# A change to a kernel

A Trainium2 kernel in raw Bass. Each change is traced through the code before it is run; then its result is given, and at the end why.

## The inputs

From the reference program:

~~~python
D_MODEL = 1024
BATCH = 1
SEQ = 256
DEPTH = 1
RET_HEADS = 8
RET_HEAD_DIM = 64
RET_WIDTH = RET_HEADS * RET_HEAD_DIM
RET_CHUNK = 128
MLA_HEADS = 8
MLA_NOPE_DIM = 64
MLA_ROPE_DIM = 32
MLA_V_DIM = 64
MLA_Q_RANK = 256
MLA_KV_RANK = 128
MLA_WIDTH = MLA_HEADS * MLA_V_DIM
MIX_WIDTH = RET_WIDTH + MLA_WIDTH
IN_WIDTH = 4 * RET_WIDTH + MLA_Q_RANK + MLA_KV_RANK + MLA_ROPE_DIM
D_FF = 2816
CONV_WIDTH = 3
Q_BLOCK = 128
ROPE_BASE = 10000.0
EPS = 1e-6
DEPTH_2 = 2
GRID_W = 64
CTX_LEN = 256
LN_EPS = 1e-5
HEAD_DIM = 64
N_HEADS_A = D_MODEL // (2 * HEAD_DIM)
V_DIM = 2 * HEAD_DIM
QK_W = N_HEADS_A * 2 * HEAD_DIM
V_W = N_HEADS_A * V_DIM
ATTN_OUT = V_W
ATTN_SCALE = HEAD_DIM ** -0.5
ROPE_AXIS_PAIRS = HEAD_DIM // 4
CHUNK = 128
SGU_GROUPS = 4
SGU_W = D_MODEL // 2
SGU_GC = SGU_W // SGU_GROUPS
AB_IN = 2 * QK_W + V_W + 2 * SGU_W
AB_OUT = ATTN_OUT + SGU_W
AB_SPLITS = [QK_W, 2 * QK_W, 2 * QK_W + V_W, 2 * QK_W + V_W + SGU_W]
POOL_WINDOWS = (2, 4, 8, 16)
P_HEADS = 8
def setup_inputs(seed=0):
    out = dict(first_inputs(seed))
    for name, value in second_inputs(seed + 1).items():
        if name != "x":
            out[name + "_2"] = value
    return out
def setup_inputs(seed=0):
    import zlib
    import numpy as np
    out = dict(_drawn_inputs(seed))
    spreads = {}
    factors = {'ret_gn_w': 21.324,
     'mla_q_norm_w': 8.0,
     'mla_kv_norm_w': 7.782,
     'ffn_norm_w': 3.328,
     'conv_b': 14.672,
     'ada_b_2': 2.952,
     'diff_lam_2': 5.43,
     'diff_norm_g_2': 21.4,
     'sgu_ln_g_2': 23.136,
     'sgu_ln_b_2': 47.829,
     'sgu_b_2': 7.76,
     'pool_scale_2': 4.804}
    for name, (base, spread) in spreads.items():
        noise = np.random.default_rng([zlib.crc32(name.encode()), seed]).standard_normal(out[name].shape)
        drawn = base * np.exp(spread * noise) if base else spread * noise
        out[name] = __import__('jax').numpy.asarray(drawn.astype(out[name].dtype))
    for name, factor in factors.items():
        out[name] = (out[name] * factor).astype(out[name].dtype)
    return out
~~~

## The kernel

This version passes the check below. Parts that the changes do not touch are left out, as marked.

~~~python
import math
import numpy as np
import concourse.bass as bass
# ... lines 4 to 10 stand in the diff
ACT = mybir.ActivationFunctionType
AX = mybir.AxisListType.X
SLOTS = 4
SPLITS = 3
# ... lines 15 to 20 left out
TWO_PI = 2.0 * math.pi
C1 = 6.28125
C2 = float(np.float32(np.floor((TWO_PI - C1) * 2.0 ** 20) / 2.0 ** 20))
# ... lines 24 to 29 stand in the diff
    for name, n in (("attn", 8), ("gn", 4), ("qn", 2), ("kvn", 1), ("ffn", 8), ("cw", 132), ("cb", 44),
                    ("dng", 1), ("sgb", 4), ("ps", 8), ("c", 8), ("cc", 8), ("fn", 8),
                    ("lg", 24), ("lb", 24)):
# ... lines 33 to 37 left out
T_PEER = (141, 431)
T_PIN, T_PG, T_PO, T_END = 413, 421, 423, 703
STAGE = ([(T_IN, "in"), (T_UQ, "lat"), (T_WO, "wo"), (T_UP, "up"), (T_DN, "dn"), (T_AB, "ab"), (T_ABO, "abo"),
          (T_PEER[0], "peer0"), (T_PIN, "pool"), (T_PEER[1], "peer1")])
# ... lines 42 to 44 left out
    def mark(self, *events, by=1):
        self.n += by
        for e in events:
            self.when[e] = self.n
        return self.sem, by
    def at(self, event):
        return self.sem, self.when[event] if self.strict else self.when.get(event, 1)
    def now(self):
        return self.sem, max(self.n, 1)
class Tally:
# ... lines 55 to 58 left out
    memset = iota = affine_select = dma_start = indirect_dma_start = wait_ge = then_inc = _nothing
def ada_plan():
# ... lines 61 to 64 left out
    for stage, n, k in room:
        here = plan[(stage, n)] = []
        for _ in range(k):
            if due is not None:
# ... lines 69 to 75 left out
    assert step == 96 and due is None
    return plan
ADA_PLAN = ada_plan()
# ... lines 79 to 84 stand in the diff
    def __init__(self, nc, A, out):
        self.nc, self.A, self.out = nc, A, out
        self.lines = {}
# ... lines 88 to 90 left out
        self.ring = f("ring", [128, SLOTS, 1024])
        self.spl = f("spl", [128, SPLITS, 2, 1024], F32R)
        self.hT = f("hT", [128, 2, 8, 256], F32R)
        self.ident = f("ident", [128, 128])
        self.iot = f("iot", [128, 128])
        self.ones = f("ones", [128, 128])
        self.cols = f("cols", [128, 288])
# ... lines 98 to 105 stand in the diff
        a = self.overlay
        self.xr = a("xr", 0, [128, 2, 1024])
        self.aring = a("aring", 2048, [128, ASLOTS, 1024])
# ... lines 109 to 157 left out
        self.S = a("S", 0, [128, 128, 256])
# ... lines 159 to 164 left out
        self.idx = a("idx", 30976, [128, 16, 16])
        self.idu = a("idu", 31232, [128, 16, 16], U32)
        self.bv = a("bv", 31488, [128, 8, 16])
# ... lines 168 to 179 stand in the diff
        self.mR = a("mR", 20480, [128, 2, 8, 256], F32R)
        self.ln = {}
        for key, at in (("abo", 30720), ("peer0", 2048), ("pool", 13312), ("peer1", 2048)):
            self.ln[key] = [a(f"{n}_{key}", at + i * 1024, [128, w]) for i, (n, w) in
# ... lines 184 to 186 left out
        self.src = self.weight_tiles()
        self.smat = 0
# ... lines 189 to 197 left out
        self.lst, self.lag, self.lnb = s(24), s(4), s(2)
        self.zs = s(8)
        self.ld = [self.line(f"ring{i}_loaded") for i in range(SLOTS)]
# ... lines 201 to 207 stand in the diff
        self.ada_pe = self.line("ada_pe")
        self.ada_act = self.line("ada_act")
# ... lines 210 to 216 stand in the diff
    def overlay(self, name, word, shape, dt=F32):
        return self.nc.alloc_sbuf_tensor_at(name, shape, dt, offset=self.base + 4 * (self.arena + word))
# ... lines 219 to 225 stand in the diff
            self.lines[name] = Line(self.nc.alloc_semaphore(f"s_{name}"))
        return self.lines[name]
    def stage(self, name):
        return self.line(f"{name}_pe"), self.line(f"{name}_act"), self.line(f"{name}_dve")
    def begin(self):
# ... lines 231 to 236 stand in the diff
        return self.spl[:, n % SPLITS, 0, :], self.spl[:, n % SPLITS, 1, :]
    def wcol(self, name, i=0):
        return self.cols[:, COLS[name] + i:COLS[name] + i + 1]
    def cols8(self, name, i=0):
        return self.cols[:, COLS[name] + 8 * i:COLS[name] + 8 * i + 8]
    def weight_tiles(self):
        A = self.A
        src = [A["w_in"][n] for n in range(20)]
        src += [A["w_uq"][k * 128:(k + 1) * 128, :] for k in range(2)]
        src.append(A["w_ukv"])
        src += [A["w_out"][n] for n in range(8)]
        for f in range(22):
            src += [A["w_up"][f], A["w_up"][f + 22]]
        src += [A["w_down"][k * 128:(k + 1) * 128, :] for k in range(22)]
        src += [A["ab_in"][(n + 24) % 32] for n in range(32)]
        src += [A["ab_out"][n] for n in range(12)]
        for l in range(2):
            if l:
                src += [A["pool_in"][n] for n in range(8)]
                src += [A["pool_grp"][n] for n in range(2)]
                src += [A["pool_out"][n] for n in range(8)]
            src += [A["peer_wq"][l, n] for n in range(16)]
            src += [A["peer_u"][l, n] for n in range(128)]
            src += [A["peer_v"][l, n] for n in range(128)]
        assert len(src) == T_END
        return src
# ... lines 263 to 272 left out
def pe_fold(q, P, slot):
    b = P.ps[7]
    for kind, i in ADA_PLAN[slot]:
        if kind != "fold":
            continue
# ... lines 278 to 292 left out
                q.matmul(b[:, 7:8], P.acc[:, z, 896:1024], P.ones[:, 0:1], start=True, stop=True).then_inc(
                    *P.ada_pe.mark(("cols", i, z), ("fold", i)))
# ... lines 295 to 301 stand in the diff
    q.wait_ge(*P.set_pool.at("ones"))
    for c in range(5):
# ... lines 304 to 320 left out
def pe_latents(q, P):
    ipe, iact, idve = P.stage("in")
    pe, act, dve = P.stage("lat")
    q.wait_ge(*P.set_pool.at("ident"))
# ... lines 325 to 337 left out
    for tb in range(2):
# ... lines 339 to 346 left out
    for i, (lo, hi) in enumerate(((0, 480), (480, 768))):
        for tb in range(2):
            o = P.ps[2 * i + tb][:, 0:hi - lo]
# ... lines 350 to 353 left out
            mm3(q, o, cut(both(cT), lambda v: v[:, 0, tb * 128:(tb + 1) * 128]), cut(s0, lambda v: v[:, lo:hi]),
                True, False)
            t = mm3(q, o, cut(both(cT), lambda v: v[:, 1, tb * 128:(tb + 1) * 128]), cut(s1, lambda v: v[:, lo:hi]),
# ... lines 357 to 361 left out
        for tb in range(2):
# ... lines 363 to 367 left out
def pe_retention(q, P):
# ... lines 369 to 383 left out
    for h in range(8):
# ... lines 385 to 388 left out
        c = slice(h * 64, h * 64 + 64)
# ... lines 390 to 396 left out
def pe_mla(q, P):
# ... lines 398 to 426 left out
    for h in range(10):
# ... lines 428 to 446 left out
        if h >= 2:
            g = h - 2
            s = P.sT[:, g % 2, :]
            c = slice(g * 64, g * 64 + 64)
# ... lines 451 to 457 left out
def pe_turns(q, P, pe, done, banks, nk, src, *first):
    nb = len(banks)
    for g0 in range(0, nk, 2 * nb):
        for tb in range(2):
            for k in range(g0, min(g0 + 2 * nb, nk)):
# ... lines 463 to 468 left out
                if k % 4 == 0 or k == g0:
                    q.wait_ge(*src(k, tb)[1])
                o = k % 2 * 256 + tb * 128
                t = q.transpose(b[:, o:o + 128], src(k, tb)[0], P.ident[:, :])
                if tb and k % 2:
                    t.then_inc(*pe.mark(("turn", k // 2)))
def pe_wo(q, P):
# ... lines 476 to 480 left out
    for c in range(2):
        for p in range(4):
            n = T_WO + 4 * c + p
            sl = pe_take(q, P, n)
            for ks in range(2):
                k = 2 * p + ks
                if c == 0:
                    q.wait_ge(*dve.at(("lo", k)))
# ... lines 489 to 499 left out
def pe_up(q, P):
    wpe, wact, wdve = P.stage("wo")
    pe, act, dve = P.stage("up")
    before = max(i for s in ADA_PLAN if s[0] in ("in", "ret", "mla", "wo") for kind, i in ADA_PLAN[s] if kind == "fold")
# ... lines 504 to 506 left out
    for f in range(22):
        b = P.ps[f % 4]
        for part in range(2):
# ... lines 510 to 518 left out
            for k in range(8):
                if f == 0 and part == 0:
                    q.wait_ge(*dve.at(("lo", k)))
# ... lines 522 to 532 left out
        for tb in range(2):
# ... lines 534 to 544 left out
def pe_ab(q, P):
# ... lines 546 to 551 left out
    for i, c in enumerate(AB_CHUNK):
        ctx = c in (2, 3, 4, 5)
        bb = (0, 1, 2, 3) if i % 2 == 0 else (4, 5, 6, 7)
        for p in range(4):
            n = T_AB + 4 * i + p
            sl = pe_take(q, P, n)
            for ks in range(2):
                k = 2 * p + ks
                for z in range(2 if ctx else 1):
                    if z and i == 4:
                        q.wait_ge(*dve.at(("cR", k)))
                    elif i == 0:
                        q.wait_ge(*dve.at(("lo", k)))
# ... lines 565 to 573 left out
    for tb in range(2):
# ... lines 575 to 597 left out
def pe_diff(q, P):
    bpe, bact, bdve = P.stage("ab")
    pe, act, dve = P.stage("da")
    for name, banks, src, col, fin in (("QT", (2, 3), P.Q, 0, "q"), ("KTc", (4, 5), P.KC, 0, None),
                                       ("KT", (6, 7), P.K, 0, "k")):
        done = dve if name == "KTc" else act
        for g in range(4):
# ... lines 605 to 613 left out
            for kk in (2 * g, 2 * g + 1):
                for tb in range(2):
# ... lines 616 to 620 left out
                    t = q.transpose(b[:, o:o + 128], src[:, tb, kk * 128:(kk + 1) * 128], P.ident[:, :])
            t.then_inc(*pe.mark((name, g)))
    def scores(n):
        h, tb = n // 2, n % 2
# ... lines 625 to 662 left out
def pe_abo(q, P):
    apE, aact, adve = P.stage("da")
    bdve = P.stage("ab")[2]
    pe, act, dve = P.stage("abo")
    def src(k, tb):
        return (P.MB[:, tb, k * 128:(k + 1) * 128],
                adve.at(("head", tb, k // 4 * 4)) if k < 8 else bdve.at(("gated", tb)))
    pe_turns(q, P, pe, lambda k: act.at(("turn", k)), (0, 1, 2, 3), 12, src,
             aact.at(("x", 14, 0)), aact.at(("x", 14, 1)), aact.at(("x", 15, 0)), aact.at(("x", 15, 1)))
    for c in range(2):
        for p in range(6):
            n = T_ABO + 6 * c + p
            sl = pe_take(q, P, n)
            for ks in range(2):
                k = 2 * p + ks
                if c == 0:
                    q.wait_ge(*dve.at(("lo", k)))
# ... lines 680 to 690 left out
def pe_pool(q, P):
    vpe, vact, vdve = P.stage("peer0")
    pe, act, dve = P.stage("pool")
    pe_turns(q, P, pe, None, (0, 1, 2, 3), 8,
             lambda k, tb: (P.xr[:, tb, k * 128:(k + 1) * 128], ln_out(vact, vdve, tb, k // 4)),
             vdve.at("gates1"), vact.at(("gelu", 63)), vact.at(("gelu", 62)), vdve.at("gates1"))
    for c in range(2):
        for p in range(4):
            n = T_PIN + 4 * c + p
            sl = pe_take(q, P, n)
            for ks in range(2):
                k = 2 * p + ks
                if c == 0:
                    q.wait_ge(*dve.at(("lo", k)))
# ... lines 705 to 722 left out
        for tb in range(2):
# ... lines 724 to 760 left out
def act_hi(q, P, n):
    while P.hi_next <= min(n, T_END - 1):
        m = P.hi_next
        w = P.src[m].shape[1]
        q.wait_ge(*P.ld[m % SLOTS].at(m))
        if m >= SPLITS:
            q.wait_ge(*P.used(m - SPLITS))
        q.activation(P.spl[:, m % SPLITS, 0, 0:w], P.ring[:, m % SLOTS, 0:w], ACT.Copy).then_inc(*P.hi.mark(m))
        P.hi_next += 1
def act_gates(q, P, slot):
    for kind, i in ADA_PLAN[slot]:
        l, qn = ADA_TASK[i if kind == "fold" else 0]
        if kind != "fold" or qn not in (2, 5):
            continue
# ... lines 775 to 784 left out
def act_row(q, P, name, dst, r, w=1024):
    q.dma_start(dst, P.A["rows"][r:r + 1, 0:w].to_broadcast([128, w])).then_inc(
        *P.line(f"{name}_loaded").mark(name, by=16))
def act_ln_rows(q, P, key, l, j):
    gb, lg, lb, yy = P.ln[key]
    r = 2 * l + j
    q.wait_ge(*P.line(f"gate{r}_stored").at("row"))
    q.dma_start(gb[:, :], P.gsc[r:r + 1, :].to_broadcast([128, 1024])).then_inc(
        *P.line(f"{key}_gb_loaded").mark(f"{key}_gb", by=16))
    act_row(q, P, f"{key}_lg", lg[:, :], 1 + 2 * r)
    act_row(q, P, f"{key}_lb", lb[:, :], 2 + 2 * r)
def act_in(q, P):
    A = P.A
# ... lines 798 to 803 left out
    act_hi(q, P, 1)
# ... lines 805 to 808 left out
    act_hi(q, P, 2)
# ... lines 810 to 813 left out
    q.wait_ge(*P.set_dve.at("eps"))
    q.activation(P.cs[:, 0, :, :], kk, ACT.Sin, scale=-1.0, bias=P.eps1[:, 2:3]).then_inc(*act.mark("cos"))
    for n in range(20):
        c = n // 4
        act_hi(q, P, n + 2)
# ... lines 819 to 836 left out
def act_latents(q, P):
    ipe, iact, idve = P.stage("in")
    pe, act, dve = P.stage("lat")
    act_hi(q, P, T_UKV)
# ... lines 841 to 847 left out
        for tb in range(2):
# ... lines 849 to 854 left out
    for i, (lo, hi) in enumerate(((0, 480), (480, 768))):
        for tb in range(2):
            q.wait_ge(*pe.at(("mq", i, tb)))
            q.activation(P.mq[:, tb, lo // 96:hi // 96, :].rearrange("p h d -> p (h d)"),
                         P.ps[2 * i + tb][:, 0:hi - lo], ACT.Copy, scale=P.rs2[:, tb:tb + 1]).then_inc(
# ... lines 860 to 862 left out
        for tb in range(2):
# ... lines 864 to 867 left out
    act_hi(q, P, T_WO + 2)
# ... lines 869 to 873 left out
    for tb in range(2):
# ... lines 875 to 878 left out
    for tb in range(2):
# ... lines 880 to 911 left out
def act_wo(q, P):
    mdve = P.stage("mla")[2]
    pe, act, dve = P.stage("wo")
    for k in range(8):
        if k % 2 == 0:
            q.wait_ge(*pe.at(("turn", k // 2)))
        if k >= 4:
            q.wait_ge(*dve.at(("lo", k - 4)))
# ... lines 920 to 925 left out
    for c in range(2):
        for p in range(4):
            act_hi(q, P, T_WO + 4 * c + p + 2)
            act_gates(q, P, ("wo", 4 * c + p))
        for tb in range(2):
# ... lines 931 to 938 left out
def act_consts_ab(q, P):
    A = P.A
# ... lines 941 to 949 left out
def act_up(q, P):
# ... lines 951 to 954 left out
        q.activation(half(P.hn, 0, c), half(P.xr, 0, c), ACT.Copy, scale=P.rs4[:, 0:1]).then_inc(
            *act.mark(("hn", 0, c)))
# ... lines 957 to 963 left out
    for f in range(22):
        for part in range(2):
            act_hi(q, P, T_UP + 2 * f + part + 2)
# ... lines 967 to 977 left out
def act_down(q, P):
    pe, act, dve = P.stage("dn")
    for k in range(22):
        act_hi(q, P, T_DN + k + 2)
# ... lines 982 to 985 left out
    for tb in range(2):
# ... lines 987 to 994 left out
        q.activation(half(P.xr, 0, c), half(P.xr, 0, c), ACT.Copy, scale=P.rs5[:, 0:1]).then_inc(
            *act.mark(("xn", 0, c)))
# ... lines 997 to 1002 left out
def act_ab(q, P):
# ... lines 1004 to 1007 left out
    for i, c in enumerate(AB_CHUNK):
        bb = 0 if i % 2 == 0 else 4
        for p in range(4):
            act_hi(q, P, T_AB + 4 * i + p + 2)
        if i == 0:
            q.wait_ge(*dact.at(("sq", 1, 1)))
        for tb in range(2):
# ... lines 1015 to 1031 left out
def act_diff(q, P):
# ... lines 1033 to 1035 left out
    act_ln_rows(q, P, "abo", 0, 0)
# ... lines 1037 to 1069 left out
def act_ln(q, P, key, act, dve):
    gb, lg, lb, yf = P.ln[key]
    yy = yf[:, :].rearrange("p (t n) -> p t n", t=2)
    for tb in range(2):
# ... lines 1074 to 1082 left out
def act_abo(q, P):
    pe, act, dve = P.stage("abo")
    for k in range(12):
        if k % 2 == 0:
            q.wait_ge(*pe.at(("turn", k // 2)))
        if k >= 4:
            q.wait_ge(*dve.at(("lo", k - 4)))
# ... lines 1090 to 1097 left out
    for n in range(12):
        act_hi(q, P, T_ABO + n + 2)
    act_ln(q, P, "abo", act, dve)
def act_peer(q, P, l):
    T = T_PEER[l]
    before = P.stage(("abo", "pool")[l])
    pe, act, dve = P.stage(f"peer{l}")
    key = ("abo", "pool")[l]
    tmp = P.ln[key][3][:, :].rearrange("p (a n) -> p a n", a=4)
# ... lines 1107 to 1109 left out
    q.wait_ge(*dve.at(("lo", 7)))
# ... lines 1111 to 1113 left out
    for f in range(16):
        act_hi(q, P, T + f + 2)
# ... lines 1116 to 1120 left out
        for tb in range(2):
# ... lines 1122 to 1126 left out
    for p in range(32):
        act_u(q, P, l, p)
        if p % 16 == 12:
            q.wait_ge(*dve.at(("gtop", p // 16)))
# ... lines 1131 to 1136 stand in the diff
    for j in range(128):
        if j < 62 or 64 <= j < 126:
            act_ws(q, P, l, j + 2)
        act_hi(q, P, T + 144 + j + 2)
# ... lines 1141 to 1146 left out
def act_u(q, P, l, p):
    T = T_PEER[l] + 16
    pe, act, dve = P.stage(f"peer{l}")
    act_hi(q, P, T + 2 * p + 3)
# ... lines 1151 to 1153 left out
    elif p == 32:
        q.wait_ge(*dve.at(("route", 1)))
    q.activation(P.S[:, 2 * p:2 * p + 2, :].rearrange("p j t -> p (j t)"), P.ps[1 + p % 2][:, :],
                 ACT.Gelu_apprx_tanh).then_inc(*act.mark(("gelu", p)))
def act_ws(q, P, l, j):
    pe, act, dve = P.stage(f"peer{l}")
    if j % 64 == 0:
        q.wait_ge(*dve.at(("gm", j // 64, 31)))
    if j >= 3:
        q.wait_ge(*pe.at(("v", j - 3)))
    q.activation(P.Ws[:, j % 3, 0, :], P.S[:, j, :], ACT.Copy).then_inc(*act.mark(("ws", j)))
def act_pool(q, P):
    vpe, vact, vdve = P.stage("peer0")
# ... lines 1167 to 1170 left out
    tmp = P.ln["peer0"][3][:, :].rearrange("p (a n) -> p a n", a=4)
    act_turned(q, pe, act, P.ps, tmp, P.adc[:, 1, 1, :], P.adc[:, 1, 0, :])
    for c in range(2):
        for p in range(4):
            act_hi(q, P, T_PIN + 4 * c + p + 2)
        for tb in range(2):
            q.wait_ge(*pe.at(("k", c, 7, tb)))
            q.activation(half(P.pp, tb, c), P.ps[4 + 2 * c + tb][:, :], ACT.Copy).then_inc(*act.mark(("pp", c, tb)))
    for g in range(4):
# ... lines 1180 to 1184 left out
        if g % 2:
            act_hi(q, P, T_PG + g // 2 + 2)
    for n in range(8):
        act_hi(q, P, T_PO + n + 2)
# ... lines 1189 to 1203 left out
def hilo(q, L, dst, k, x, *event):
    q.tensor_copy(dst[:, 0, k, :], x).then_inc(*L.mark())
    q.wait_ge(*L.now())
    q.tensor_tensor(dst[:, 1, k, :], x, dst[:, 0, k, :].bitcast(F32), ALU.subtract).then_inc(*L.mark(*event))
# ... lines 1208 to 1234 left out
def dve_rope(q, L, dst, x, hf, cosA, sinA, scr, event):
    heads = x.shape[1]
    cb = bc(cosA.unsqueeze(1), [128, heads, hf])
    sb = bc(sinA.unsqueeze(1), [128, heads, hf])
# ... lines 1239 to 1246 left out
    q.tensor_tensor(dst[:, :, 0:hf], t1, t2, ALU.subtract).then_inc(*L.mark())
# ... lines 1248 to 1258 left out
    q.wait_ge(*act.at("sd" + name))
    q.reciprocal(rs, rs).then_inc(*L.mark("rs" + name))
def dve_in(q, P):
# ... lines 1262 to 1267 stand in the diff
            q.wait_ge(*P.line(f"xT{k // 4}_loaded").at("xT"))
        q.tensor_scalar(P.xTf[:, k, :], P.xTf[:, k, :], P.wcol("attn", k), None, ALU.mult).then_inc(*dve.mark())
# ... lines 1270 to 1276 left out
    for tb in range(2):
# ... lines 1278 to 1282 left out
    q.tensor_scalar(kk, kk, MAGIC, None, ALU.subtract).then_inc(*dve.mark())
# ... lines 1284 to 1317 left out
        for tb in range(2):
# ... lines 1319 to 1322 left out
def dve_retention(q, P):
# ... lines 1324 to 1333 left out
    def ropes(tb):
# ... lines 1335 to 1344 left out
        q.tensor_copy(P.mk[:, tb, :, 64:96], bc(kpe, [128, 8, 32])).then_inc(*dve.mark(("mkr", tb)))
# ... lines 1346 to 1352 left out
def dve_mla(q, P):
# ... lines 1354 to 1362 left out
    for h in range(10):
# ... lines 1364 to 1376 left out
        for tb in range(2):
# ... lines 1378 to 1380 left out
            if h == 1:
# ... lines 1382 to 1386 left out
                q.tensor_tensor(v, v, bc(m.unsqueeze(2), [128, 8, 64]), ALU.subtract).then_inc(
# ... lines 1388 to 1393 left out
            elif h == 3:
# ... lines 1395 to 1397 left out
                q.tensor_tensor(v, v, bc(w.unsqueeze(2), [128, 8, 64]), ALU.mult).then_inc(*dve.mark())
# ... lines 1399 to 1408 left out
    for tb in range(2):
        q.tensor_tensor(P.mixed[:, tb, 512:1024].rearrange("p (h d) -> p h d", d=64),
                        P.ps[tb][:, :].rearrange("p (h d) -> p h d", d=64), bc(r3[:, :, tb:tb + 1], [128, 8, 64]),
                        ALU.mult).then_inc(*dve.mark(("mix", "m", tb)))
def dve_wo(q, P):
    pe, act, dve = P.stage("wo")
    for k in range(8):
        q.wait_ge(*act.at(("turn", k)))
        hilo(q, dve, P.hT, k, P.tmpR[:, k // 2 % 2, k % 2 * 256:k % 2 * 256 + 256], ("lo", k))
# ... lines 1418 to 1421 left out
        for tb in range(2):
# ... lines 1423 to 1426 left out
def dve_up(q, P):
# ... lines 1428 to 1433 left out
    for k in range(8):
        q.wait_ge(*act.at(("turn", k)))
        hilo(q, dve, P.hT, k, P.tmpf[:, k // 2, k % 2 * 256:k % 2 * 256 + 256], ("lo", k))
# ... lines 1437 to 1461 left out
    for tb in range(2):
# ... lines 1463 to 1481 left out
def dve_ab(q, P):
    pe, act, dve = P.stage("ab")
    dve_folds(q, P, dve)
    for k in range(8):
        q.wait_ge(*act.at(("turn", k)))
        hilo(q, dve, P.hT, k, P.tmpb[:, k // 2, k % 2 * 256:k % 2 * 256 + 256], ("lo", k))
    q.wait_ge(*P.line("fnr_loaded").at("fnr"))
    for tb in range(2):
# ... lines 1490 to 1524 left out
    q.tensor_tensor(P.lam, P.lm[:, 3:4], P.lm[:, 2:3], ALU.subtract).then_inc(*dve.mark())
    q.wait_ge(*dve.now())
    q.tensor_scalar(P.lam, P.lam, LAM_INIT, None, ALU.subtract).then_inc(*dve.mark("lam"))
    for tb in range(2):
# ... lines 1529 to 1534 left out
def dve_gate_norm(q, P, pe, act, dve):
    q.wait_ge(*P.line("slg_loaded").at("slg"))
    q.wait_ge(*P.line("slb_loaded").at("slb"))
    for tb in range(2):
# ... lines 1539 to 1545 left out
    for tb in range(2):
# ... lines 1547 to 1550 left out
        q.tensor_scalar(o, o, ag[:, 0:1], ag[:, 1:2], ALU.subtract, ALU.mult).then_inc(*dve.mark())
# ... lines 1552 to 1555 left out
def dve_diff(q, P):
# ... lines 1557 to 1579 left out
    def head_rms(h0):
# ... lines 1581 to 1586 left out
        c = slice(h0 * 128, h0 * 128 + 512)
        for tb in range(2):
            q.tensor_tensor(P.MB[:, tb, c].rearrange("p (h d) -> p h d", d=128),
                            P.Q[:, tb, c].rearrange("p (h d) -> p h d", d=128),
                            bc(hr[:, tb, h0:h0 + 4].unsqueeze(2), [128, 4, 128]), ALU.mult).then_inc(
# ... lines 1592 to 1608 left out
def dve_ln(q, P, key, pe, act, dve):
    gb, lg, lb, yf = P.ln[key]
    yy = yf[:, :].rearrange("p (t n) -> p t n", t=2)
    b0 = lambda tb, c: P.ps[4 + 2 * tb + c][:, :]
    q.wait_ge(*P.line(f"{key}_gb_loaded").at(f"{key}_gb"))
    for tb in range(2):
# ... lines 1615 to 1631 left out
        if tb:
            q.tensor_scalar(half(P.xr, 1, 0), o[0], ag[:, 0:1], ag[:, 1:2], ALU.subtract, ALU.mult).then_inc(
# ... lines 1634 to 1636 left out
def dve_abo(q, P):
    bdve = P.stage("ab")[2]
    pe, act, dve = P.stage("abo")
    q.tensor_scalar(P.dg, P.wcol("dng"), 1.0 - LAM_INIT, None, ALU.mult).then_inc(*dve.mark("dg"))
    for k in range(12):
        q.wait_ge(*act.at(("turn", k)))
        hilo(q, dve, P.MT, k, P.tmpm[:, k // 2 % 2, k % 2 * 256:k % 2 * 256 + 256], ("lo", k))
    dve_ln(q, P, "abo", pe, act, dve)
def dve_weighted(q, P, key, pe, dve):
    gb, lg, lb, yy = P.ln[key]
    q.wait_ge(*P.line(f"{key}_lg_loaded").at(f"{key}_lg"))
    q.wait_ge(*P.line(f"{key}_lb_loaded").at(f"{key}_lb"))
    for tb in range(2):
        for c in range(2):
            x = half(P.xr, tb, c)
            q.tensor_tensor(x, x, lg[:, c * 512:(c + 1) * 512], ALU.mult).then_inc(*dve.mark(("xg", tb, c)))
    for tb in range(2):
        for c in range(2):
            x = half(P.xr, tb, c)
            q.wait_ge(*dve.at(("xg", tb, c)))
            q.tensor_tensor(x, x, lb[:, c * 512:(c + 1) * 512], ALU.add).then_inc(*dve.mark(("xw", tb, c)))
def dve_modulated(q, P, key, pe, act, dve):
    tmp = P.ln[key][3][:, :].rearrange("p (a n) -> p a n", a=4)
# ... lines 1660 to 1684 stand in the diff
    x4 = P.idx[:, :, :].rearrange("p (h z) a -> p h z a", z=2)
    q.tensor_tensor(P.cand[:, :].rearrange("p (h a b) -> p h a b", h=8, a=16),
                    bc(v4[:, :, 0, :].unsqueeze(3), [128, 8, 16, 16]),
# ... lines 1688 to 1705 stand in the diff
    q.wait_ge(*dve.now())
    q.tensor_tensor(P.ij[:, 2, :].rearrange("p (h c) -> p h c", c=16), P.bv[:, :, :],
                    bc(P.bv[:, :, 0:1], [128, 8, 16]), ALU.subtract).then_inc(*dve.mark(("gtop", tb)))
    q.tensor_scalar(P.bqu[:, 0, :], P.bpu[:, :], 4, None, ALU.logical_shift_right).then_inc(*dve.mark())
    q.tensor_scalar(P.bqu[:, 1, :], P.bpu[:, :], 15, None, ALU.bitwise_and).then_inc(*dve.mark())
    q.wait_ge(*dve.now())
    q.tensor_copy(P.bq[:, :, :], P.bqu[:, :, :]).then_inc(*dve.mark())
# ... lines 1713 to 1723 stand in the diff
    gt = P.ij[:, 2, :].rearrange("p (h c) -> p h c", c=16)
    q.wait_ge(*act.at(("gexp", tb)))
    q.tensor_reduce(P.zs, gt, AX, ALU.add).then_inc(*dve.mark())
    q.wait_ge(*dve.now())
# ... lines 1728 to 1792 stand in the diff
def dve_pool(q, P):
# ... lines 1794 to 1799 stand in the diff
        q.wait_ge(*pe.at(("m", pair)))
        q.tensor_copy(x.rearrange("p a t -> p (a t)"), P.ps[pair % 2][:, :]).then_inc(*dve.mark(("mTf", pair)))
        q.wait_ge(*dve.now())
        q.tensor_copy(hi, x).then_inc(*dve.mark())
        q.wait_ge(*dve.now())
        q.tensor_tensor(lo, x, hi.bitcast(F32), ALU.subtract).then_inc(*dve.mark(("m_lo", pair)))
# ... lines 1806 to 1809 left out
def dve_out(q, P):
# ... lines 1811 to 1815 left out
    for c in range(2):
        x, w = half(P.xr, 1, c), slice(c * 512, (c + 1) * 512)
# ... lines 1818 to 1836 left out
def pe_peer(q, P, l):
    T = T_PEER[l]
    b4act, b4dve = P.stage(("abo", "pool")[l])[1:]
# ... lines 1840 to 1846 left out
    for f in range(16):
        n = T + f
# ... lines 1849 to 1851 left out
        for k in range(8):
            if f == 0:
                q.wait_ge(*dve.at(("lo", k)))
# ... lines 1855 to 1862 left out
        for tb in range(2):
# ... lines 1864 to 1871 left out
    for p in range(32):
        pe_u(q, P, l, p)
        if p % 16 == 13:
            tb = p // 16
            q.wait_ge(*dve.at(("gsoft", tb)))
            q.wait_ge(*(dve.at(("rtout", 0)) if tb else act.at(("q", 4))))
# ... lines 1878 to 1889 left out
def pe_u(q, P, l, p):
# ... lines 1891 to 1893 left out
    for d in range(2):
        n = T_PEER[l] + 16 + 2 * p + d
# ... lines 1896 to 1900 left out
def pe_scatter(q, P, l, half_, r):
    pe, act, dve = P.stage(f"peer{l}")
    b = P.ps[3 if r % 2 else 0]
    if half_ == 0 and r < 2:
        q.wait_ge(*(act.at(("q", 7)) if r else dve.at(("rtout", 1))))
    else:
        q.wait_ge(*dve.at(("gm", half_, r - 2) if r >= 2 else ("gm", 0, 30 + r)))
    for g in (2 * r, 2 * r + 1):
# ... lines 1909 to 1916 stand in the diff
    n = T_PEER[l] + 144 + j
    sl = pe_take(q, P, n)
    q.wait_ge(*dve.at(("ws", j)))
    for tb in range(2):
        for c in range(2):
            if j == 0:
                q.wait_ge(*act.at(("sc", tb, 8 + 4 * c)))
            t = mm3(q, P.ps[4 + 2 * tb + c][:, :], cut(both(P.Ws[:, j % 3, :, :]), lambda v: v[:, tb * 128:(tb + 1) * 128]),
# ... lines 1925 to 1943 left out
def pool_program(q, P):
    c = P.set_pool
# ... lines 1946 to 1949 left out
                    pattern=[[-1, 128]], channel_multiplier=1).then_inc(*c.mark("ident"))
    q.iota(P.iot[:, :], pattern=[[1, 128]], base=0, channel_multiplier=0,
# ... lines 1952 to 1961 stand in the diff
    q.wait_ge(*P.line("peer1_lg_loaded").at("peer1_lg"))
    q.wait_ge(*P.line("peer1_lb_loaded").at("peer1_lb"))
    for c in range(2):
        x, w = half(P.xr, 0, c), slice(c * 512, (c + 1) * 512)
        q.wait_ge(*ln_out(act, dve, 0, c))
        q.tensor_tensor(x, x, lg[:, w], ALU.mult).then_inc(*end.mark())
        q.wait_ge(*end.now())
        q.tensor_tensor(x, x, lb[:, w], ALU.add).then_inc(*end.mark(("out", 0, c)))
# ... lines 1970 to 1976 stand in the diff
    k = s % 8
    if s >= ASLOTS:
# ... lines 1979 to 1981 left out
def sp_ada_bias(q, P, i):
# ... lines 1983 to 1985 left out
    else:
        q.wait_ge(*P.set_pool.at("abr0"))
# ... lines 1988 to 1992 left out
    after = {}
    for (stage, n), here in ADA_PLAN.items():
        after.setdefault(ADA_AFTER[stage](n), []).extend(s for kind, s in here if kind == "step")
    return after
def sp_program(q, P):
# ... lines 1998 to 2001 left out
    for n in range(1, SLOTS):
# ... lines 2003 to 2008 left out
    for n in range(SLOTS, T_END):
        for l in range(2):
            if n == T_PEER[l] + 6:
# ... lines 2012 to 2016 left out
            elif n == T_PEER[l] + 211:
# ... lines 2018 to 2028 left out
    for tb in range(2):
        for c in range(2):
            w = slice(c * 512, (c + 1) * 512)
# ... lines 2032 to 2042 left out
    P = Plan(nc, A, out)
# ... lines 2044 to 2048 left out
def _shape_constants():
    f = np.float32
    inv = (np.float32(10000.0) ** (-np.arange(0, 64, 2, dtype=f) / f(64))).astype(f)
    lg = np.log1p(-np.power(2.0, -5.0 - np.arange(8, dtype=np.float64)))
    j = np.arange(128)[:, None]
    i = np.arange(256)[None, :]
    m = np.zeros((128, 8, 384), f)
    for h in range(8):
        for lo, jb, ii in ((0, 0, i), (256, 1, i[:, 128:])):
            d = ii - (j + 128 * jb)
            v = np.where(d >= 0, np.exp(lg[h] * np.maximum(d, 0)), 0.0) * 0.125
            m[:, h, lo:lo + v.shape[1]] = v
    am = np.zeros((128, 384), f)
    q = np.arange(128)[:, None]
    am[:, 0:128] = np.where(np.arange(128)[None, :] <= q, 0.0, NEG)
    am[:, 128:384] = np.where(np.arange(256)[None, :] <= q + 128, 0.0, NEG)
    row = np.repeat(np.arange(4, dtype=f), 64)
    col = np.tile(np.arange(64, dtype=f), 4)
    inv2 = (np.float32(10000.0) ** (-np.arange(16, dtype=f) / f(16))).astype(f)
    ang = np.concatenate([row[:, None] * inv2, col[:, None] * inv2], -1).astype(f)
    c, s = np.cos(ang).astype(f), np.sin(ang).astype(f)
    tab = np.stack([c * f(0.125), s * f(0.125), c, s]).reshape(4, 2, 128, 32).transpose(2, 0, 1, 3)
    pm = np.zeros((4, 256, 256), f)
    for g, w in enumerate((2, 4, 8, 16)):
        for p in range(256):
            lo, hi = max(p - w // 2, 0), min(p + w - w // 2, 256)
            pm[g, lo:hi, p] = 1.0 / (hi - lo)
            pm[g, p, p] -= 1.0
    pm = pm.reshape(4, 2, 128, 256).transpose(2, 0, 1, 3)
    return {"invf": np.ascontiguousarray(np.broadcast_to(inv, (128, 32))), "rmask": m, "amask": am,
            "tab": np.ascontiguousarray(tab), "pm": np.ascontiguousarray(pm)}
def _two_k(w, width=512):
    k, n = w.shape
    nc_ = -(-n // width)
    o = np.zeros((nc_, k // 256, 128, 2, width), w.dtype)
    v = w.reshape(k // 256, 2, 128, n)
    for c in range(nc_):
        part = v[:, :, :, c * width:(c + 1) * width]
        o[c, :, :, :, 0:part.shape[3]] = part.transpose(0, 2, 1, 3)
    return o.reshape(-1, 128, 2 * width)
def _by_col(w):
    k, n = w.shape
    return np.ascontiguousarray(w.reshape(k // 128, 128, n // 128, 128).transpose(2, 1, 0, 3)).reshape(
        n // 128, 128, (k // 128) * 128)
def _col(v):
    return np.asarray(v).reshape(-1, 128).T
def kernel(**inputs):
# ... lines 2096 to 2102 left out
    a["xT"] = I["x"][0].T
    a["ctxT"] = I["ctx_2"][0].T
    a["pos"] = I["positions"].reshape(2, 128).T
# ... lines 2106 to 2144 left out
    for name, v in a.items():
        v = _np.ascontiguousarray(v)
        arrays[f"in_{name}"] = v
        aps[name] = nc.dram_tensor(f"in_{name}", v.shape, _mybir.dt.from_np(v.dtype), kind="ExternalInput").ap()
# ... lines 2149 to 2152 left out
~~~

## The check

Each version is built for the chip and then run in the instruction-level simulator with its race detector on. The run must end, and the outputs must be finite and agree with the reference within bounds. A version can fail by a data race, a semaphore race, a deadlock, NaN or inf, wrong values, a read of memory that it has not written, or a refusal by the build. The simulator fills memory that was never written with NaN and refuses most reads of bytes that still belong to an earlier tile.

## Change 1, to the kernel above

~~~diff
--- before.py
+++ after.py
@@ -4,7 +4,7 @@
 from concourse import mybir
 F32 = mybir.dt.float32
 F32R = mybir.dt.float32r
-BF16 = mybir.dt.bfloat16
+F16 = mybir.dt.float16
 U32 = mybir.dt.uint32
 I32 = mybir.dt.int32
 ALU = mybir.AluOpType
@@ -24,6 +24,7 @@
 C3 = float(np.float32(TWO_PI - C1 - C2))
 MAGIC = 12582912.0
 MSC = (64 + 32) ** -0.5
+GSCALE = 32768.0
 COLS = {}
 def _cols():
     at = 0
@@ -79,6 +80,13 @@
 ADA_TASK = [(l, qn) for l in range(2) for qn in range(6)]
 def ada_two(i):
     return i < 2
+def lo_on_dve(n):
+    for T in T_PEER:
+        if T <= n < T + 80:
+            return (n - T) % 2 == 1
+        if T + 80 <= n < T + 272:
+            return True
+    return False
 def bc(ap, shape):
     return ap.to_broadcast(shape)
 class Plan:
@@ -98,8 +106,9 @@
         self.adc = f("adc", [128, 2, 4, 8])
         self.adx = f("adx", [128, 2, 8])
         self.RT = f("RT", [128, 2, 256])
-        self.GP = f("GP", [128, 256, 3], BF16)
-        self.sm = f("sm", [128, 512])
+        self.G = f("G", [128, 2, 256])
+        self.iot16 = f("iot16", [128, 128], F16)
+        self.sm = f("sm", [128, 320])
         self.eps1 = f("eps1", [128, 8])
         self.arena = self.at_word
         self.ps = [nc.alloc_psum_tensor(f"ps{i}", [128, 512], F32) for i in range(8)]
@@ -168,12 +177,11 @@
         self.bpu = a("bpu", 31616, [128, 128], U32)
         self.bqu = a("bqu", 31744, [128, 2, 128], U32)
         self.bq = a("bq", 32000, [128, 2, 128])
-        self.gx = a("gx", 32256, [128, 128])
+        self.g16 = a("g16", 32256, [128, 128], F16)
         self.ij = a("ij", 32384, [128, 3, 128])
-        self.Ab = a("Ab", 32768, [128, 2, 4, 128], BF16)
-        self.Bb = a("Bb", 33280, [128, 2, 4, 3, 64], BF16)
-        self.Eb = a("Eb", 34048, [128, 2, 4, 64], BF16)
-        self.Ws = a("Ws", 34304, [128, 3, 2, 256], F32R)
+        self.Ab = a("Ab", 32768, [128, 4, 4, 128], F16)
+        self.Bb = a("Bb", 33792, [128, 4, 4, 2, 64], F16)
+        self.Ws = a("Ws", 34816, [128, 3, 2, 256], F32R)
         self.pp = a("pp", 7168, [128, 2, 1024])
         self.pm = a("pm", 9216, [128, 4, 2, 256])
         self.mTf = a("mTf", 11264, [128, 8, 256])
@@ -201,7 +209,8 @@
         self.ald = [self.line(f"ada{i}_loaded") for i in range(ASLOTS)]
         self.abl = [self.line(f"adab{i}_loaded") for i in range(2)]
         self.hi = self.line("split_hi")
-        self.lo = self.line("split_lo")
+        self.lo_pool = self.line("split_lo_pool")
+        self.lo_dve = self.line("split_lo_dve")
         self.set_pool = self.line("consts_pool")
         self.set_dve = self.line("consts_dve")
         self.ada_dve = self.line("ada_dve")
@@ -210,7 +219,7 @@
         self.stored = self.line("stored")
         self.begin()
     def fixed(self, name, shape, dt=F32):
-        words = int(np.prod(shape[1:])) * (2 if dt == BF16 else 4) // 4
+        words = int(np.prod(shape[1:])) * (2 if dt == F16 else 4) // 4
         t = self.nc.alloc_sbuf_tensor_at(name, shape, dt, offset=self.base + 4 * self.at_word)
         self.at_word += words
         return t
@@ -219,7 +228,7 @@
     def small(self, n):
         a = self.smat
         self.smat += n
-        assert self.smat <= 512
+        assert self.smat <= 320
         return self.sm[:, a:a + n]
     def line(self, name):
         if name not in self.lines:
@@ -231,6 +240,9 @@
         for x in self.lines.values():
             x.n = 0
         self.hi_next = 0
+        self.lo_next = 0
+    def lo_at(self, n):
+        return (self.lo_dve if lo_on_dve(n) else self.lo_pool).at(n)
     def used(self, n):
         return self.line([s for t, s in STAGE if t <= n][-1] + "_pe").at(("used", n))
     def tile(self, n):
@@ -295,7 +307,7 @@
 def fold_out(P, i):
     return (P.ada_act if ADA_TASK[i][1] in (2, 5) else P.ada_dve).at(("fold", i))
 def pe_take(q, P, n):
-    q.wait_ge(*P.lo.at(n))
+    q.wait_ge(*P.lo_at(n))
     return P.tile(n)
 def pe_in(q, P):
     pe, act, dve = P.stage("in")
@@ -1131,6 +1143,7 @@
             q.activation(P.ij[:, 2, :], P.ij[:, 2, :], ACT.Exp).then_inc(*act.mark(("gexp", p // 16)))
     for g in range(32):
         if g == 31:
+            act_hi(q, P, T + 144)
             act_ws(q, P, l, 0)
             act_ws(q, P, l, 1)
         act_u(q, P, l, 32 + g)
@@ -1262,6 +1275,8 @@
     pe, act, dve = P.stage("in")
     for i, v in enumerate((EPS, LN_EPS, math.pi / 2, 0.0)):
         q.memset(P.eps1[:, i:i + 1], v).then_inc(*P.set_dve.mark(*(["eps"] if i == 3 else [])))
+    q.wait_ge(*P.set_pool.at("iota"))
+    q.tensor_copy(P.iot16[:, :], P.iot[:, :]).then_inc(*P.set_dve.mark("iot16"))
     q.wait_ge(*P.line("cols_loaded").at("cols"))
     for k in range(8):
         if k % 4 == 0:
@@ -1660,25 +1675,29 @@
     for k in range(8):
         q.wait_ge(*act.at(("turn", k)))
         hilo(q, dve, P.hT, k, tmp[:, k // 2, k % 2 * 256:k % 2 * 256 + 256], ("lo", k))
-    dve_weighted(q, P, key, pe, dve)
 def dve_route_top(q, P, l, tb, act, dve):
     sc = P.sc[:, tb]
     for g in range(16):
         if g % 4 == 0:
             q.wait_ge(*act.at(("sc", tb, g)))
         q.max(P.vals[:, g, 0:8], sc[:, g, :]).then_inc(*dve.mark(("v", tb, g)))
+    dve_lo(q, P)
     for g in range(16):
         q.wait_ge(*dve.at(("v", tb, g)))
         q.max_index(P.idu[:, g, 0:8], P.vals[:, g, 0:8], sc[:, g, :]).then_inc(*dve.mark(("i", tb, g)))
+    dve_lo(q, P)
     for g in range(16):
         q.wait_ge(*dve.at(("i", tb, g)))
         q.match_replace(sc[:, g, :], P.vals[:, g, 0:8], sc[:, g, :], NEG).then_inc(*dve.mark(("m", tb, g)))
+    dve_lo(q, P)
     for g in range(16):
         q.wait_ge(*dve.at(("m", tb, g)))
         q.max(P.vals[:, g, 8:16], sc[:, g, :]).then_inc(*dve.mark(("v2", tb, g)))
+    dve_lo(q, P)
     for g in range(16):
         q.wait_ge(*dve.at(("v2", tb, g)))
         q.max_index(P.idu[:, g, 8:16], P.vals[:, g, 8:16], sc[:, g, :]).then_inc(*dve.mark())
+    dve_lo(q, P)
     q.wait_ge(*dve.now())
     q.tensor_copy(P.idx[:, :, :], P.idu[:, :, :]).then_inc(*dve.mark())
     v4 = P.vals[:, :, :].rearrange("p (h z) a -> p h z a", z=2)
@@ -1688,18 +1707,23 @@
                     bc(v4[:, :, 1, :].unsqueeze(2), [128, 8, 16, 16]), ALU.add).then_inc(*dve.mark())
     bu = P.bpu[:, :].rearrange("p (h c) -> p h c", c=16)
     ch = P.cand[:, :].rearrange("p (h n) -> p h n", h=8)
+    dve_lo(q, P)
     q.wait_ge(*dve.now())
     for h in range(8):
         q.max(P.bv[:, h, 0:8], ch[:, h, :]).then_inc(*dve.mark(("bv", tb, h)))
+    dve_lo(q, P)
     for h in range(8):
         q.wait_ge(*dve.at(("bv", tb, h)))
         q.max_index(bu[:, h, 0:8], P.bv[:, h, 0:8], ch[:, h, :]).then_inc(*dve.mark(("bi", tb, h)))
+    dve_lo(q, P)
     for h in range(8):
         q.wait_ge(*dve.at(("bi", tb, h)))
         q.match_replace(ch[:, h, :], P.bv[:, h, 0:8], ch[:, h, :], NEG).then_inc(*dve.mark(("bm", tb, h)))
+    dve_lo(q, P)
     for h in range(8):
         q.wait_ge(*dve.at(("bm", tb, h)))
         q.max(P.bv[:, h, 8:16], ch[:, h, :]).then_inc(*dve.mark(("bv2", tb, h)))
+    dve_lo(q, P)
     for h in range(8):
         q.wait_ge(*dve.at(("bv2", tb, h)))
         q.max_index(bu[:, h, 8:16], P.bv[:, h, 8:16], ch[:, h, :]).then_inc(*dve.mark())
@@ -1713,11 +1737,13 @@
     e3 = P.eq[:, :].rearrange("p (n a) -> p n a", a=16)
     e4 = P.eq[:, :].rearrange("p (h c a) -> p h c a", h=8, c=16)
     for z in range(2):
+        dve_lo(q, P)
         q.wait_ge(*dve.now())
         q.tensor_tensor(e3, bc(P.iot[:, 0:16].unsqueeze(1), [128, 128, 16]),
                         bc(P.bq[:, z, :].unsqueeze(2), [128, 128, 16]), ALU.is_equal).then_inc(*dve.mark())
         q.wait_ge(*dve.now())
         q.tensor_tensor(e4, e4, bc(x4[:, :, z, :].unsqueeze(2), [128, 8, 16, 16]), ALU.mult).then_inc(*dve.mark())
+        dve_lo(q, P)
         q.wait_ge(*dve.now())
         q.tensor_reduce(P.ij[:, z, :], e3, AX, ALU.add).then_inc(*dve.mark(("ij", tb)))
 def dve_route_out(q, P, l, tb, pe, act, dve):
@@ -1728,65 +1754,90 @@
     q.reciprocal(P.zs, P.zs).then_inc(*dve.mark())
     q.wait_ge(*dve.now())
     q.tensor_tensor(gt, gt, bc(P.zs.unsqueeze(2), [128, 8, 16]), ALU.mult).then_inc(*dve.mark(("gsoft", tb)))
+    c = slice(tb * 128, (tb + 1) * 128)
     q.wait_ge(*pe.at(("rt", tb)))
-    q.tensor_copy(P.RT[:, :, tb * 128:(tb + 1) * 128], P.ps[0][:, 0:256].rearrange("p (z t) -> p z t", z=2)).then_inc(
-        *dve.mark())
-    q.tensor_copy(P.gx[:, :], P.ps[0][:, 256:384]).then_inc(*dve.mark(("rtout", tb)))
-    for j in range(3):
-        g = P.GP[:, tb * 128:(tb + 1) * 128, j]
-        q.wait_ge(*dve.now())
-        q.tensor_copy(g, P.gx[:, :]).then_inc(*dve.mark(("route", tb)))
-        if j < 2:
-            q.wait_ge(*dve.now())
-            q.tensor_tensor(P.gx[:, :], P.gx[:, :], g, ALU.subtract).then_inc(*dve.mark())
-def dve_gbuild(q, P, half_, g, pe, dve):
-    i, t0 = g % 2, 4 * g
-    if half_ or g >= 2:
-        q.wait_ge(*pe.at(("scat", half_ - (g < 2), (g - 2) % 64)))
-    q.tensor_tensor(P.Ab[:, i, :, :], bc(P.iot[:, :].unsqueeze(1), [128, 4, 128]),
-                    bc(P.RT[:, 0, t0:t0 + 4].unsqueeze(2), [128, 4, 128]), ALU.is_equal).then_inc(*dve.mark())
-    q.tensor_tensor(P.Eb[:, i, :, :], bc(P.iot[:, 64 * half_:64 * half_ + 64].unsqueeze(1), [128, 4, 64]),
-                    bc(P.RT[:, 1, t0:t0 + 4].unsqueeze(2), [128, 4, 64]), ALU.is_equal).then_inc(*dve.mark())
+    q.tensor_copy(P.RT[:, :, c], P.ps[0][:, 0:256].rearrange("p (z t) -> p z t", z=2)).then_inc(*dve.mark())
+    q.tensor_scalar(P.G[:, 0, c], P.ps[0][:, 256:384], GSCALE, None, ALU.mult).then_inc(*dve.mark(("rtout", tb)))
     q.wait_ge(*dve.now())
-    q.tensor_tensor(P.Bb[:, i, :, :, :], bc(P.Eb[:, i, :, :].unsqueeze(2), [128, 4, 3, 64]),
-                    bc(P.GP[:, t0:t0 + 4, :].unsqueeze(3), [128, 4, 3, 64]), ALU.mult).then_inc(
-        *dve.mark(("gab", half_, g)))
+    q.tensor_copy(P.g16[:, :], P.G[:, 0, c]).then_inc(*dve.mark())
+    q.wait_ge(*dve.now())
+    q.tensor_tensor(P.G[:, 1, c], P.G[:, 0, c], P.g16[:, :], ALU.subtract).then_inc(*dve.mark(("route", tb)))
+def dve_gbuild(q, P, half_, r, pe, dve):
+    if half_ or r >= 2:
+        q.wait_ge(*pe.at(("scat", half_ - (r < 2), 2 * ((r - 2) % 32) + 1)))
+    for g in (2 * r, 2 * r + 1):
+        for u in range(4):
+            t = 4 * g + u
+            q.tensor_scalar(P.Ab[:, g % 4, u, :], P.iot16[:, :], P.RT[:, 0, t:t + 1], None, ALU.is_equal).then_inc(
+                *dve.mark())
+            for j in range(2):
+                q.tensor_scalar(P.Bb[:, g % 4, u, j, :], P.iot16[:, 64 * half_:64 * half_ + 64],
+                                P.RT[:, 1, t:t + 1], P.G[:, j, t:t + 1], ALU.is_equal, ALU.mult).then_inc(
+                    *dve.mark(*([("gab", half_, g)] if u == 3 and j else [])))
 def dve_gates(q, P, half_, r, pe, act, dve):
-    w = P.S[:, 64 * half_:64 * half_ + 64, 8 * r:8 * r + 8].rearrange("p j t -> p t j")
-    g = P.ps[3 if r % 2 else 0][:, :].rearrange("p (t j) -> p t j", j=64)
+    w = P.S[:, 64 * half_:64 * half_ + 64, 8 * r:8 * r + 8]
+    g = P.ps[3 if r % 2 else 0][:, :].rearrange("p (t j) -> p j t", j=64)
     q.wait_ge(*pe.at(("scat", half_, 2 * r + 1)))
     if r == 0:
         q.wait_ge(*act.at(("gelu", 32 * half_ + 31)))
-    q.tensor_tensor(w, g, w, ALU.mult).then_inc(*dve.mark(("gm", half_, r), *(["gates1"] if half_ and r == 31 else [])))
+    q.scalar_tensor_tensor(out=w, in0=g, scalar=1.0 / GSCALE, in1=w, op0=ALU.mult, op1=ALU.mult).then_inc(
+        *dve.mark(("gm", half_, r), *(["gates1"] if half_ and r == 31 else [])))
+def dve_lo(q, P, upto=None):
+    while upto is None or P.lo_next <= upto:
+        n = P.lo_next
+        P.lo_next += 1
+        if lo_on_dve(n):
+            w = P.src[n].shape[1]
+            q.wait_ge(*P.hi.at(n))
+            q.tensor_tensor(P.spl[:, n % SPLITS, 1, 0:w], P.ring[:, n % SLOTS, 0:w],
+                            P.spl[:, n % SPLITS, 0, 0:w].bitcast(F32), ALU.subtract).then_inc(*P.lo_dve.mark(n))
+            if upto is None:
+                return
 def dve_ws(q, P, j, act, dve):
     q.wait_ge(*act.at(("ws", j)))
     q.tensor_tensor(P.Ws[:, j % 3, 1, :], P.S[:, j, :], P.Ws[:, j % 3, 0, :].bitcast(F32), ALU.subtract).then_inc(
         *dve.mark(("ws", j)))
 def dve_peer(q, P, l):
+    T = T_PEER[l]
     pe, act, dve = P.stage(f"peer{l}")
-    dve_modulated(q, P, ("abo", "pool")[l], pe, act, dve)
+    key = ("abo", "pool")[l]
+    dve_modulated(q, P, key, pe, act, dve)
+    dve_lo(q, P, T + 2)
+    dve_weighted(q, P, key, pe, dve)
+    dve_lo(q, P, T + 16)
     for tb in range(2):
         q.wait_ge(*dve.now())
         dve_route_top(q, P, l, tb, act, dve)
+        dve_lo(q, P, T + 16 + 30 + 32 * tb)
         dve_route_out(q, P, l, tb, pe, act, dve)
+    dve_lo(q, P, T + 16 + 65)
+    q.wait_ge(*P.set_dve.at("iot16"))
     q.wait_ge(*dve.now())
     dve_gbuild(q, P, 0, 0, pe, dve)
-    dve_gbuild(q, P, 0, 1, pe, dve)
-    for half_ in range(2):
-        for r in range(32):
-            dve_gates(q, P, half_, r, pe, act, dve)
-            if half_ == 0 and r == 31:
-                q.wait_ge(*dve.now())
-                dve_ws(q, P, 0, act, dve)
-                dve_ws(q, P, 1, act, dve)
-            if r < 31 or half_ == 0:
-                h2, r2 = (half_, r + 1) if r < 31 else (1, 0)
-                dve_gbuild(q, P, h2, 2 * r2, pe, dve)
-                dve_gbuild(q, P, h2, 2 * r2 + 1, pe, dve)
-            for j in (2 * r + 2, 2 * r + 3):
-                if half_ and j < 64:
-                    dve_ws(q, P, j, act, dve)
-    for j in range(64, 128):
+    for r in range(32):
+        dve_lo(q, P, T + 16 + 66 + 2 * r)
+        dve_gates(q, P, 0, r, pe, act, dve)
+        if r < 31:
+            dve_gbuild(q, P, 0, r + 1, pe, dve)
+        else:
+            q.wait_ge(*dve.now())
+            dve_ws(q, P, 0, act, dve)
+            dve_ws(q, P, 1, act, dve)
+            dve_gbuild(q, P, 1, 0, pe, dve)
+        dve_lo(q, P, T + 16 + 67 + 2 * r)
+    for r in range(32):
+        dve_lo(q, P, T + 144 + 2 * r + 2)
+        dve_gates(q, P, 1, r, pe, act, dve)
+        if r < 31:
+            dve_gbuild(q, P, 1, r + 1, pe, dve)
+            dve_ws(q, P, 2 * r + 2, act, dve)
+        dve_lo(q, P, T + 144 + 2 * r + 3)
+        if r < 31:
+            dve_ws(q, P, 2 * r + 3, act, dve)
+    dve_ws(q, P, 64, act, dve)
+    dve_ws(q, P, 65, act, dve)
+    for j in range(66, 128):
+        dve_lo(q, P, T + 144 + j)
         dve_ws(q, P, j, act, dve)
     q.wait_ge(*P.line("x_back").at(l))
     dve_ln(q, P, f"peer{l}", pe, act, dve)
@@ -1794,6 +1845,7 @@
     vact, vdve = P.stage("peer0")[1:]
     pe, act, dve = P.stage("pool")
     dve_modulated(q, P, "peer0", pe, act, dve)
+    dve_weighted(q, P, "peer0", pe, dve)
     for pair in range(4):
         x = P.mTf[:, 2 * pair:2 * pair + 2, :]
         hi, lo = P.mR[:, 0, 2 * pair:2 * pair + 2, :], P.mR[:, 1, 2 * pair:2 * pair + 2, :]
@@ -1909,8 +1961,8 @@
         q.wait_ge(*dve.at(("gab", half_, g)))
         for u in range(4):
             o = g % 2 * 256 + u * 64
-            for j in range(3):
-                t = q.matmul(b[:, o:o + 64], P.Ab[:, g % 2, u, :], P.Bb[:, g % 2, u, j, :], start=j == 0, stop=j == 2)
+            for j in range(2):
+                t = q.matmul(b[:, o:o + 64], P.Ab[:, g % 4, u, :], P.Bb[:, g % 4, u, j, :], start=j == 0, stop=j == 1)
         t.then_inc(*pe.mark(("scat", half_, g)))
 def pe_v(q, P, l, j):
     pe, act, dve = P.stage(f"peer{l}")
@@ -1952,10 +2004,12 @@
            allow_small_or_imprecise_dtypes=True).then_inc(*c.mark("iota"))
     q.memset(P.abr[:, :, :], 0.0).then_inc(*c.mark("abr0"))
     for n in range(T_END):
+        if lo_on_dve(n):
+            continue
         w = P.src[n].shape[1]
         q.wait_ge(*P.hi.at(n))
         q.tensor_tensor(P.spl[:, n % SPLITS, 1, 0:w], P.ring[:, n % SLOTS, 0:w],
-                        P.spl[:, n % SPLITS, 0, 0:w].bitcast(F32), ALU.subtract).then_inc(*P.lo.mark(n))
+                        P.spl[:, n % SPLITS, 0, 0:w].bitcast(F32), ALU.subtract).then_inc(*P.lo_pool.mark(n))
     gb, lg, lb, yy = P.ln["peer1"]
     act, dve = P.stage("peer1")[1:]
     end = P.line("end_pool")
@@ -1970,7 +2024,7 @@
 def sp_load(q, P, n):
     w = P.src[n].shape[1]
     if n >= SLOTS:
-        q.wait_ge(*P.lo.at(n - SLOTS))
+        q.wait_ge(*P.lo_at(n - SLOTS))
     q.dma_start(P.ring[:, n % SLOTS, 0:w], P.src[n]).then_inc(*P.ld[n % SLOTS].mark(n, by=16))
 def sp_ada(q, P, s):
     l, qn = ADA_TASK[s // 8]
~~~

### Trace

1. Hunks in order.
- BF16 becomes F16; GSCALE = 32768 is added.
- `lo_on_dve(n)`: for T = 141 and 431, odd offsets 0..79 and all offsets 80..271 go to DVE.
- Fixed SBUF: GP out; G and iot16 in; sm 512 to 320.
- Overlays: gx becomes g16; Ab and Bb become four-deep; Eb goes; Ws moves to 34816.
- The `lo` line becomes `lo_pool` and `lo_dve`, with `lo_at` and `lo_next`.
- `pe_take` and `sp_load` wait on `lo_at`.
- ACT gets `act_hi(q, P, T + 144)` before `act_ws(0)`.
- DVE makes iot16. `dve_weighted` moves to the callers. `dve_lo` calls are spread through the routing.
- Route out, gbuild, gates and the `dve_peer` order are rewritten. The scatter uses two matmuls. The pool engine skips DVE tiles.

2. Space, in words per partition. Fixed change: -384 (GP) + 512 (G) + 64 (iot16) - 192 (sm) = 0, so the arena start stays. Ab is 4·4·128 halves = 1024 words, 32768..33792. Bb is 4·4·2·64 halves = 1024, ending at 34816. Ws is 1536, ending at 36352, against 35840 before. The printed fixed tensors sum to 16504; with 36352 that is 52856 words, 211424 bytes. The Trainium skill's SBUF page leaves about 208 KiB usable, so about 1,400 bytes remain past these printed tensors. Lines 88 to 90 and the base are left out; no printed line exceeds the room. The sm assert at 320 depends on left-out `s(...)` calls.

3. Overlap: S covers words 0..32768, so g16 (32256) and ij lie inside it, under columns j ≥ 126. Could a gelu overwrite g16 before its last read? The last read is the subtract that marks `("route", tb)`, and `act_u` at p = 32 waits `("route", 1)`. Gelus below 32 reach only word 16384. Ab and Bb lie over the abo lb and yy rows. lb is read by `dve_weighted` and yy by `hilo`, both on DVE before the `q.wait_ge(*dve.now())` ahead of routing. Closed.

4. iot16: DVE waits `set_pool.at("iota")`, copies and marks set_dve 5; "eps" stays 4. `dve_peer` waits "iot16" before the first gbuild. The pool engine's iota depends on nothing from DVE, so no cycle arises.

5. Arithmetic. A softmax weight is at most 1, so G[:,0] ≤ 32768, under the F16 maximum of 65504. G[:,1] is the exact rounding residue, and its write follows `dve.now()` after g16. Bb j = 0 rounds G to F16 and j = 1 rounds the residue, giving about 22 bits. Indices 0..127 are exact in F16. Both pointer scalars, RT and G, are fp32 and so share a dtype, as the VectorE page requires of two [P,1] scalars. The gates multiply by 1/32768, a power of two. G is written for both 128-column blocks, tb 0 and 1, before gbuild.

6. Gates: the old view was `(t j) -> p t j` with S transposed; the new view is `p j t` with S as stored. Element (j, t) still meets PSUM column t·64 + j. One input is PSUM and one SBUF, which is legal. Scatter: `start=j == 0, stop=j == 1`, each 64-column group closing before the next starts in the bank, so clearing the bank's bits loses no unfinished sum.

7. Ab/Bb reuse. Slot g % 4. At r = 2, g = 4, 5 overwrite slots 0, 1, and the wait is `scat(0, 2*0+1)` = scat 1. In half 1, r = 0 waits scat(0, 61) (slots of g = 60, 61), and r = 1 waits scat(0, 63). At r = 31 the wait is scat(half, 59), the users of slots 2, 3. `gab` is marked on u = 3, j = 1, the group's last write. Bank 0's first scatter waits `("rtout", 1)`, now on the second PSUM read. Closed.

8. Is the DVE lo ordered in the rings? DVE waits `hi.at(n)`; ACT reached it after the load and `used(n-3)`. SP reuses the slot after `lo_at(n-4)`, PE reads after `lo_at(n)`. Tiles split between two lines each have their own counter, so neither line's count is met by the other.

9. Can DVE block itself in early peer? T+1 is marked hi in abo or pool (129+11+2 = 142; 423+7+2 = 432). DVE does it after modulated, before weighted. SP's load of T+5 waits for it, while T+6's insertion is left out; DVE's weighted needs only lg/lb rows, loaded on the ACT queue. `dve_lo(T+16)` ends at T+15, before the score waits. hi(T+15) needs used(T+12), whose lo is the pool engine's.

10. Routing: fourteen single calls, ten before the eq loop and four in it. For tb 0 they cover T+17..T+43, then `dve_lo(T+46)` adds T+45. gtop follows ten, up to T+35, whose hi is in `act_u(8)`, before ACT waits on gtop at p = 12. T+43 is split in `act_u(12)`, before that wait. T+45's hi is in `act_u(13)`, needing used(T+42), which is `pe_u(13)`, issued before PE's gsoft wait. For tb 1, T+47..T+73 then T+77; hi(T+77) in `act_u(29)` needs used(T+74), in `pe_u(29)`, also before the gsoft wait. No cycle.

11. Half 0. Before the loop T+79, 80, 81 are done, and hi(T+81) needs only `pe_u(31)`. At r, lo(T+82+2r) needs used(T+79+2r), `pe_u(31+r)`, whose tiles DVE finished at r-1. lo(T+83+2r) follows gates r and needs `pe_u(32+r)`'s first tile, already split. At r = 31, lo(T+144) precedes gates(0,31), while `act_ws(0)` waits gm(0,31). Would ACT stall before hi(T+144)? The added `act_hi(q, P, T + 144)` comes first and needs used(T+141), `pe_u(62)`. Without that line this would be a cycle; with it, closed. T+145 then needs `act_u(63)`, after DVE has done ws 0 and 1. PE's loop order (lines 1878 to 1889) is left out.

12. Half 1. At r, hi(T+146+2r) follows `act_ws(2r+2)`, which waits v(2r-1); DVE has done ws up to 2r+1 and lo to T+145+2r. At r = 0, act_ws(2) has no v wait. Then ws(2r+2), lo(T+147+2r) needing v(2r), and ws(2r+3) match ACT's order. At r = 31, lo T+208 and T+209 match ACT's j = 62 and 63, where act_ws(64) can wait gm(1,31), already issued. From j = 66, lo(T+144+j) then ws(j) both need v(j-3). The last is T+271. Where ACT issues 64 and 65 is in a left-out line; either place near j = 63 fits.

13. Pool stage: `dve_weighted` is called again in `dve_pool`, so no update is lost. The pool engine's tail keeps its own waits.

14. Weighing: no fault was found in the printed lines. The riskiest new access is DVE's lo of T+144 ahead of gates(0,31), closed by `act_hi(q, P, T + 144)`. Remaining doubt is PE's left-out loop order, the sm total and the close space sum. The forecast is that the check passes.

Verdict before the run: it passes the check (chance of passing: 80 in 100).

### Result

The version passed the check. It also gave the right result on a Trainium2 chip.

## Why change 1 passed

A near version deadlocked:

~~~text
DeadlockException: Deadlock detected!
simulate(): machine quiescent with 53 timeline(s) still parked — deadlock:
  core 0 I-19262: parked on SemWait { wait: SyncWait { sync_type: semaphore, id: 152, ant_name: Some("s_peer0_dve"), wait_mode: sem_ge_imm, wait_value: Some(1102), wait_reg: None }, receive_overhead_ns: 8 }
  core 0 I-24536: parked on SemWait { wait: SyncWait { sync_type: semaphore, id: 110, ant_name: Some("s_split_hi"), wait_mode: sem_ge_imm, wait_value: Some(286), wait_reg: None }, receive_overhead_ns: 7 }
[cut]
~~~

From that version to this one:

~~~diff
--- before.py
+++ after.py
@@ -1144,4 +1144,5 @@
     for g in range(32):
         if g == 31:
+            act_hi(q, P, T + 144)
             act_ws(q, P, l, 0)
             act_ws(q, P, l, 1)
~~~

The easiest place to break was the end of the first gating half in `dve_peer`. At r = 31, `dve_lo(q, P, T + 16 + 66 + 2 * r)` splits tile T+144 before `dve_gates(q, P, 0, r, pe, act, dve)` marks gm(0,31). On ACT, `act_ws(q, P, l, 0)` waits for gm(0,31), and it stands before `act_u(63)`, whose `act_hi(q, P, T + 2 * p + 3)` would otherwise be the first call to reach T+144.

The added `act_hi(q, P, T + 144)` marks that tile before ACT starts that wait. It needs only the load and PE's use of T+141, in `pe_u(62)`, which depends on neither side.

The near version lacks just that line. Its message fits: `s_split_hi` is marked once per tile in order, so 286 is tile 285 = 141 + 144, and `lo_on_dve` gives that tile to DVE alone. The other parked wait, `s_peer0_dve` at 1102, is likely ACT's wait for gm(0,31); the message does not name the event, and the list is cut.

The deciding rule comes from the code: each engine's program here issues its waits in order, so the producing call must precede a wait that depends on it.

The trace in hindsight. The forecast was right. Step 11 decided it and named the line. False words there: "whose tiles DVE finished at r-1". `pe_u(31+r)` uses T+78+2r and T+79+2r, split at r-2, or before the loop for r = 0 and 1, except T+78, which `lo_on_dve` leaves to the pool engine.

Step 10: "T+47..T+73 then T+77" drops T+75; `dve_lo` up to T+78 adds both.

Step 12: "already issued" is wrong for T+208: at r = 31 `dve_lo` for T+208 precedes `dve_gates(q, P, 1, r, pe, act, dve)`. So "either place near j=63 fits" is unsupported: `act_ws` of 64 before the split of T+208 would close the same cycle (not run). Its "match ACT's order" is also false: ACT issues `act_ws` of 2r+3 before the hi of T+147+2r, and DVE takes them the other way round. This is harmless, because on ACT both wait for v(2r), and beyond that the hi waits only for its load, whose slot DVE freed earlier.

Steps 2, 11 and 12 rested on left-out lines. The pass settles the sm assert and the build's space, and the unseen PE and ACT orders, as built.

To carry over. When work on a shared tile stream moves to an engine whose results another engine waits for, compare, at each half's last trip, where the producer marks the tile with where it waits for the consumer's later result.
